# MLP up-projection: four output blocks packed into two PSUM banks per set, with ReLU moved to the scalar engine

A Trainium2 kernel in raw Bass, reviewed for correctness before it was run.

## The reference

~~~python
import jax, jax.numpy as jnp
from jax import lax
import numpy as np
D_MODEL = 2048
BATCH = 1
SEQ = 256
DEPTH = 2
HEAD_DIM = 128
N_SB_HEADS = D_MODEL // (2 * HEAD_DIM)
N_FOX_HEADS = D_MODEL // (2 * HEAD_DIM)
SB_WIDTH = N_SB_HEADS * HEAD_DIM
FOX_WIDTH = N_FOX_HEADS * HEAD_DIM
IN_WIDTH = 3 * SB_WIDTH + 3 * FOX_WIDTH + N_FOX_HEADS
N_MLA_HEADS = 16
Q_LORA_RANK = 512
KV_LORA_RANK = 512
QK_NOPE_DIM = 128
QK_ROPE_DIM = 64
QK_HEAD_DIM = QK_NOPE_DIM + QK_ROPE_DIM
V_HEAD_DIM = 128
DOWN_WIDTH = Q_LORA_RANK + KV_LORA_RANK + QK_ROPE_DIM
D_FF = 4 * D_MODEL
BLOCK_Q = 128
ROPE_THETA = 10000.0
EPS = 1e-6
FORGET_BIAS_CENTER = 3.0
N_EVEN = (DEPTH + 1) // 2
N_ODD = DEPTH // 2
kernel_name = "hybrid_stickbreak_fox_mla_sqrelu"
def rmsnorm(x, g):
    x32 = x.astype(jnp.float32)
    y = x32 * lax.rsqrt(jnp.mean(x32 * x32, axis=-1, keepdims=True) + EPS)
    return (y * g.astype(jnp.float32)).astype(x.dtype)
def to_heads(t, n_heads):
    b, s, _ = t.shape
    return t.reshape(b, s, n_heads, -1).transpose(0, 2, 1, 3)
def query_blocks(q):
    b, h, s, d = q.shape
    return q.reshape(b, h, s // BLOCK_Q, BLOCK_Q, d).transpose(2, 0, 1, 3, 4)
def merge_blocks(o):
    nb, b, h, bq, d = o.shape
    return o.transpose(1, 0, 3, 2, 4).reshape(b, nb * bq, h * d)
def stick_breaking_attention(q, k, v):
    s = q.shape[2]
    scale = q.shape[-1] ** -0.5
    key_pos = jnp.arange(s)
    def one_block(args):
        qb, q0 = args
        z = jnp.einsum('bhqd,bhkd->bhqk', qb, k,
                       preferred_element_type=jnp.float32) * scale
        q_pos = q0 + jnp.arange(BLOCK_Q)
        strict = key_pos[None, :] < q_pos[:, None]
        log_beta = jax.nn.log_sigmoid(z)
        log_one_minus = jnp.where(strict, jax.nn.log_sigmoid(-z), 0.0)
        suffix = lax.cumsum(log_one_minus, axis=3, reverse=True) - log_one_minus
        w = jnp.where(strict, jnp.exp(log_beta + suffix), 0.0)
        return jnp.einsum('bhqk,bhkd->bhqd', w.astype(v.dtype), v,
                          preferred_element_type=jnp.float32).astype(v.dtype)
    starts = jnp.arange(s // BLOCK_Q, dtype=jnp.int32) * BLOCK_Q
    return merge_blocks(lax.map(one_block, (query_blocks(q), starts)))
def causal_softmax_attention(q, k, v, log_decay_cum=None):
    s = q.shape[2]
    scale = q.shape[-1] ** -0.5
    key_pos = jnp.arange(s)
    def one_block(args):
        qb, q0 = args
        logits = jnp.einsum('bhqd,bhkd->bhqk', qb, k,
                            preferred_element_type=jnp.float32) * scale
        if log_decay_cum is not None:
            f_q = lax.dynamic_slice_in_dim(log_decay_cum, q0, BLOCK_Q, axis=2)
            logits = logits + f_q[..., :, None] - log_decay_cum[..., None, :]
        q_pos = q0 + jnp.arange(BLOCK_Q)
        causal = key_pos[None, :] <= q_pos[:, None]
        p = jax.nn.softmax(jnp.where(causal, logits, -jnp.inf), axis=-1)
        return jnp.einsum('bhqk,bhkd->bhqd', p.astype(v.dtype), v,
                          preferred_element_type=jnp.float32).astype(v.dtype)
    starts = jnp.arange(s // BLOCK_Q, dtype=jnp.int32) * BLOCK_Q
    return merge_blocks(lax.map(one_block, (query_blocks(q), starts)))
def apply_rope(t, positions):
    half = t.shape[-1] // 2
    inv_freq = ROPE_THETA ** (-jnp.arange(half, dtype=jnp.float32) / half)
    ang = positions.astype(jnp.float32)[:, None, :, None] * inv_freq
    cos, sin = jnp.cos(ang), jnp.sin(ang)
    t32 = t.astype(jnp.float32)
    t1, t2 = t32[..., :half], t32[..., half:]
    return jnp.concatenate([t1 * cos - t2 * sin, t2 * cos + t1 * sin], axis=-1).astype(t.dtype)
def sb_fox_mixer(h, w_in, b_f, fox_q_g, fox_k_g, w_o):
    proj = h @ w_in
    cuts = np.cumsum([SB_WIDTH] * 3 + [FOX_WIDTH] * 3)
    q_sb, k_sb, v_sb, q_fx, k_fx, v_fx, f_logit = jnp.split(proj, cuts, axis=-1)
    o_sb = stick_breaking_attention(to_heads(q_sb, N_SB_HEADS),
                                    to_heads(k_sb, N_SB_HEADS),
                                    to_heads(v_sb, N_SB_HEADS))
    log_f = jax.nn.log_sigmoid(f_logit.astype(jnp.float32) + b_f.astype(jnp.float32))
    log_f_cum = jnp.cumsum(log_f, axis=1).transpose(0, 2, 1)
    q_f = rmsnorm(to_heads(q_fx, N_FOX_HEADS), fox_q_g)
    k_f = rmsnorm(to_heads(k_fx, N_FOX_HEADS), fox_k_g)
    o_fx = causal_softmax_attention(q_f, k_f, to_heads(v_fx, N_FOX_HEADS), log_f_cum)
    return jnp.concatenate([o_sb, o_fx], axis=-1) @ w_o
def mla_mixer(h, positions, w_down, q_a_g, kv_a_g, w_uq, w_ukv, q_g, k_g, w_o):
    b, s, _ = h.shape
    down = h @ w_down
    c_q, c_kv, k_pe = jnp.split(down, [Q_LORA_RANK, Q_LORA_RANK + KV_LORA_RANK], axis=-1)
    c_q = rmsnorm(c_q, q_a_g)
    c_kv = rmsnorm(c_kv, kv_a_g)
    q = to_heads(c_q @ w_uq, N_MLA_HEADS)
    kv = to_heads(c_kv @ w_ukv, N_MLA_HEADS)
    k_nope, v = kv[..., :QK_NOPE_DIM], kv[..., QK_NOPE_DIM:]
    k_pe = jnp.broadcast_to(k_pe[:, None], (b, N_MLA_HEADS, s, QK_ROPE_DIM))
    k = jnp.concatenate([k_nope, k_pe], axis=-1)
    q = rmsnorm(q, q_g)
    k = rmsnorm(k, k_g)
    q = jnp.concatenate([q[..., :QK_NOPE_DIM], apply_rope(q[..., QK_NOPE_DIM:], positions)], axis=-1)
    k = jnp.concatenate([k[..., :QK_NOPE_DIM], apply_rope(k[..., QK_NOPE_DIM:], positions)], axis=-1)
    o = causal_softmax_attention(q, k, v)
    return o @ w_o
def squared_relu_mlp(h, w_up, w_down):
    a = jnp.square(jax.nn.relu(h @ w_up))
    return a @ w_down
def setup_inputs(seed: int = 0) -> dict:
    key = jax.random.key(seed)
    ks = jax.random.split(key, 24)
    def dense(k, shape, fan_in):
        return jax.random.normal(k, shape, jnp.float32) * (fan_in ** -0.5)
    def gain(k, shape):
        return 1.0 + 0.02 * jax.random.normal(k, shape, jnp.float32)
    x = jax.random.normal(ks[0], (BATCH, SEQ, D_MODEL), jnp.float32)
    offsets = jax.random.randint(ks[1], (BATCH, 1), 0, 2048, dtype=jnp.int32)
    positions = offsets + jnp.arange(SEQ, dtype=jnp.int32)[None, :]
    return {
        "x": x,
        "positions": positions,
        "ln_mix_g": gain(ks[2], (DEPTH, D_MODEL)),
        "ln_mlp_g": gain(ks[3], (DEPTH, D_MODEL)),
        "sf_w_in": dense(ks[4], (N_EVEN, D_MODEL, IN_WIDTH), D_MODEL),
        "sf_b_f": FORGET_BIAS_CENTER + 0.1 * jax.random.normal(ks[5], (N_EVEN, N_FOX_HEADS), jnp.float32),
        "fox_q_g": gain(ks[6], (N_EVEN, HEAD_DIM)),
        "fox_k_g": gain(ks[7], (N_EVEN, HEAD_DIM)),
        "sf_w_o": dense(ks[8], (N_EVEN, SB_WIDTH + FOX_WIDTH, D_MODEL), SB_WIDTH + FOX_WIDTH),
        "mla_w_down": dense(ks[9], (N_ODD, D_MODEL, DOWN_WIDTH), D_MODEL),
        "mla_q_a_g": gain(ks[10], (N_ODD, Q_LORA_RANK)),
        "mla_kv_a_g": gain(ks[11], (N_ODD, KV_LORA_RANK)),
        "mla_w_uq": dense(ks[12], (N_ODD, Q_LORA_RANK, N_MLA_HEADS * QK_HEAD_DIM), Q_LORA_RANK),
        "mla_w_ukv": dense(ks[13], (N_ODD, KV_LORA_RANK, N_MLA_HEADS * (QK_NOPE_DIM + V_HEAD_DIM)), KV_LORA_RANK),
        "mla_q_g": gain(ks[14], (N_ODD, QK_HEAD_DIM)),
        "mla_k_g": gain(ks[15], (N_ODD, QK_HEAD_DIM)),
        "mla_w_o": dense(ks[16], (N_ODD, N_MLA_HEADS * V_HEAD_DIM, D_MODEL), N_MLA_HEADS * V_HEAD_DIM),
        "mlp_w_up": dense(ks[17], (DEPTH, D_MODEL, D_FF), D_MODEL),
        "mlp_w_down": dense(ks[18], (DEPTH, D_FF, D_MODEL), D_FF),
    }
def reference(x, positions, ln_mix_g, ln_mlp_g, sf_w_in, sf_b_f, fox_q_g, fox_k_g, sf_w_o,
              mla_w_down, mla_q_a_g, mla_kv_a_g, mla_w_uq, mla_w_ukv, mla_q_g, mla_k_g,
              mla_w_o, mlp_w_up, mlp_w_down):
    for layer in range(DEPTH):
        i = layer // 2
        h = rmsnorm(x, ln_mix_g[layer])
        if layer % 2 == 0:
            x = x + sb_fox_mixer(h, sf_w_in[i], sf_b_f[i], fox_q_g[i], fox_k_g[i], sf_w_o[i])
        else:
            x = x + mla_mixer(h, positions, mla_w_down[i], mla_q_a_g[i], mla_kv_a_g[i],
                              mla_w_uq[i], mla_w_ukv[i], mla_q_g[i], mla_k_g[i], mla_w_o[i])
        h = rmsnorm(x, ln_mlp_g[layer])
        x = x + squared_relu_mlp(h, mlp_w_up[layer], mlp_w_down[layer])
    return x
_drawn_inputs = setup_inputs
def setup_inputs(seed=0):
    import zlib
    import numpy as np
    out = dict(_drawn_inputs(seed))
    spreads = {}
    factors = {'ln_mix_g': 3.981,
     'sf_b_f': 40.848,
     'fox_q_g': 8.0,
     'fox_k_g': 8.0,
     'mla_q_a_g': 8.0,
     'mla_kv_a_g': 8.0,
     'mla_q_g': 8.0,
     'mla_k_g': 8.0}
    for name, (base, spread) in spreads.items():
        noise = np.random.default_rng([zlib.crc32(name.encode()), seed]).standard_normal(out[name].shape)
        drawn = base * np.exp(spread * noise) if base else spread * noise
        out[name] = __import__('jax').numpy.asarray(drawn.astype(out[name].dtype))
    for name, factor in factors.items():
        out[name] = (out[name] * factor).astype(out[name].dtype)
    return out
~~~

## The kernel before

This version passed the check below.

Parts that the change does not touch are left out, as marked.

~~~python
from contextlib import ExitStack
import math
import numpy as np
import concourse.bass as bass
from concourse import mybir
F32 = mybir.dt.float32
F32R = mybir.dt.float32r
I32 = mybir.dt.int32
ALU = mybir.AluOpType
ACT = mybir.ActivationFunctionType
AX_X = mybir.AxisListType.X
P = 128
T = 256
TT = T // P
D = 2048
KT = D // P
HD = 128
NHG = 8
D_FF = 8192
NB = D_FF // D
RANK = 512
NOPE, ROPE = 128, 64
HALF = ROPE // 2
QKD = NOPE + ROPE
EPS = 1e-6
THETA = 10000.0
NEG = -1e30
SB_SCALE = HD ** -0.5
MLA_SCALE = QKD ** -0.5
N = 512
AHEAD = 4
SLOTS = 4
COL_GROUPS = ((0, 1), (2, 3))
GROUPS = 4
def plan_chunks():
    def full(matrix, col, width=N, k_tiles=KT):
        return [(matrix, 4, 4 * P * l, col, width) for l in range(k_tiles // 4)]
    first = []
# ... lines 39 to 55 left out
FAST_QUADS = 0, 1, 3, 4, 6, 7
PLAIN_QUADS = 2, 5
U_BUFFER = 0, 1, 2, 3, 0, 1
BLOCK_PIECES = 32 + 8 + 4 * len(FAST_QUADS) + 2 * len(PLAIN_QUADS) + 8
# ... lines 60 to 63 left out
P_END = P_MLP1 + NB * BLOCK_PIECES
# ... lines 65 to 109 left out
PIECES = all_pieces()
LAST_OF = {PIECES[n][1]: n for n in sorted(PIECES) if PIECES[n][0] in ("raw", "b22")}
# ... lines 112 to 118 left out
SHAPES = {**pieces_of(MIX0, P_MIX0), **pieces_of(MIX1, P_MIX1)}
# ... lines 120 to 132 left out
DOWN_BANK = (4, 6, 0, 2)
LAST_TURNS = tuple(quad_at(8) + j for j in (3, 5, 7))
LAST_TURN_BANK = 0, 4, 6
GAIN_COL = (0, 32, 16, 48)
FIRST = KT // 2
HALVED = 3
NORM_ADDED = (0, ADDED_WO0, ADDED_MLP0 + 4 * (NB - 1), ADDED_WO1)
def rows_bank(no):
    return 2 * ((no if no < len(ROWS0) else no - len(ROWS0)) % 2)
def out_bank(c):
    return 2 * ((c + 1) % 2)
def up_set(c):
    return (c + 1) % 2
def plan_steps():
# ... lines 147 to 220 left out
    for n in [*range(P_MIX0, P_MLP0), *range(P_MIX1, P_MLP1)]:
        if n >= FIRST - 1 and not any(what == "split" for what, _ in plan.get(n, [])):
            plan.setdefault(n, []).insert(0, ("split", 0))
    plan[AT0["k2"]].sort(key=lambda step: ("probs", "split").index(step[0]))
# ... lines 225 to 228 left out
STEPS = plan_steps()
def steps_after(n):
    return STEPS.get(n, [])
def build(nc, x, positions, ln_mix_g, ln_mlp_g, sf_w_in, sf_b_f, fox_q_g, fox_k_g, sf_w_o,
# ... lines 233 to 236 left out
    with ExitStack() as ctx:
        def sb(name, shape, dt=F32):
            return ctx.enter_context(nc.sbuf_tensor(name, shape, dt))
        def sem(name):
            return ctx.enter_context(nc.semaphore(name))
        x_tok = sb("x_tok", [P, TT, D])
        h = sb("h", [P, KT, 2, T], F32R)
        a = sb("a", [P, KT, 2, T], F32R)
        raw = sb("raw", [P, SLOTS, 4 * N])
        halves = sb("halves", [P, SLOTS, 2, 2 * N], F32R)
        with nc.sbuf_tensor("sd_nat", [P, 4, 2, P], F32R) as sd_nat:
            pass
        nat = sb("nat", [P, 2, TT, N])
        with nc.sbuf_tensor("mix_r", [P, 8192], F32R) as mix_r:
            pass
        mix = sb("mix", [P, 8192])
        with nc.sbuf_tensor("heads_r", [P, 7, 3 * P], F32R) as heads_r:
            pass
        heads = sb("heads", [P, 7, 3 * P])
        with nc.sbuf_tensor("side_r", [P, 2, T], F32R) as side_r:
# ... lines 257 to 259 left out
        with nc.sbuf_tensor("sd_last", [P, 4, 2, P], F32R) as sd_last:
# ... lines 261 to 310 left out
        ang = heads[:, 2, 0:2 * TT * HALF].rearrange("p (w s n) -> p w s n", w=2, s=TT)
        trig_n = heads[:, 3, 0:TT * HALF].rearrange("p (s n) -> p s n", s=TT)
        trig = heads[:, 4, 0:2 * TT * HALF].rearrange("p (w s n) -> p w s n", w=2, s=TT)
        s_buf = nat[:, 0].rearrange("p s (k t) -> p (s k) t", t=T)
        y_buf = nat[:, 1].rearrange("p s (k t) -> p (s k) t", t=T)
        zm, e0, sp, w_t = (lambda b: heads[:, b], heads[:, 2], lambda b: heads[:, 3 + b], lambda b: heads[:, 5 + b])
        sp_hi, sp_lo = (lambda b: heads_r[:, 5 + b], lambda b: heads_r[:, 3 + b])
        heads_flat = heads[:].rearrange("p b n -> p (b n)")
        u_sum = [mix[:, 4096 + 1024 * i:5120 + 1024 * i].rearrange("p (i n) -> p i n", i=2) for i in range(4)]
        v_sum = [heads_flat[:, 1024 * i:1024 * (i + 1)].rearrange("p (i n) -> p i n", i=2) for i in range(2)]
        a_sum = heads_flat[:, 2048:2560].rearrange("p (i t) -> p i t", i=4)
        c_sum = mix[:, 6144:8192].rearrange("p (i n) -> p i n", i=4)
        def sd_of(i):
            return sd[:, i] if i < 4 else (sd_last, sd_nat)[i - 4][:]
        def out_on_pool(n):
            return 16 <= n < 30
        def latent_tile(k):
            return a[:, 12 + k] if k < 4 else h[:, k]
        psum = ctx.enter_context(nc.psum_tensor("psum", [P, 8, N], F32))
        SCORES, PROBS, OUT, TURN = psum[:, 4], psum[:, 5], psum[:, 6], psum[:, 7]
        X1, X2, X3, X4, X5, X6, X7, X8 = (psum[:, b] for b in (2, 6, 4, 7, 0, 5, 1, 3))
        def head_bank(n):
            return TURN if n % 16 >= 12 and n % 2 else OUT
        raw_loaded = [sem(f"raw_loaded{i}") for i in range(SLOTS)]
        x_loaded = [sem(f"x_loaded{s}") for s in range(FIRST)]
        first_turned, first_hi, first_split = sem("first_turned"), sem("first_hi"), sem("first_split")
        first_loaded = [sem(f"first_loaded{i}") for i in range(HALVED)]
        gain0_loaded = sem("gain0_loaded")
        pos_loaded, gains_loaded, vecs_loaded = sem("pos_loaded"), sem("gains_loaded"), sem("vecs_loaded")
        hi_done, lo_done = sem("hi_done"), sem("lo_done")
        pieces_used = sem("pieces_used")
        r_ready = sem("r_ready")
        rows_read, cols_read = sem("rows_read"), sem("cols_read")
        right_read = sem("right_read")
        consts = sem("consts")
        const_step = sem("const_step")
        x_turned, h_hi = sem("x_turned"), sem("h_hi")
        gains_turned, gains_ready = sem("gains_turned"), sem("gains_ready")
        y_done, y_hi = sem("y_done"), sem("y_hi")
        split_done = sem("split_done")
        x_added = sem("x_added")
        sq_done = sem("sq_done")
        rows_stat, rows_ln = sem("rows_stat"), sem("rows_ln")
        squared = sem("squared")
        narrow_out, narrow_done = sem("narrow_out"), sem("narrow_done")
        normed = sem("normed")
        trig_args, trig_done, rope_ready = sem("trig_args"), sem("trig_done"), sem("rope_ready")
        logf_in, logf_abs, logf_ln, logf_ready = sem("logf_in"), sem("logf_abs"), sem("logf_ln"), sem("logf_ready")
        turned, turn_read = sem("turned"), sem("turn_read")
        c_turned, c_hi, c_ready = sem("c_turned"), sem("c_hi"), sem("c_ready")
        q_scaled, q_roped = sem("q_scaled"), sem("q_roped")
        pool_step = sem("pool_step")
        scores_done, scores_read = sem("scores_done"), sem("scores_read")
        cum_done, cum_hi, cum_ready, decay_ready = sem("cum_done"), sem("cum_hi"), sem("cum_ready"), sem("decay_ready")
        max_ready = sem("max_ready")
# ... lines 366 to 392 left out
        def narrow_piece(n):
            kts, width = shape_of(n)
            return halves[:, n % SLOTS].rearrange("p w n -> p (w n)")[:, 0:2 * kts * width]\
                .rearrange("p (k w n) -> p k w n", k=kts, w=2)
        def half_piece(n, which):
            kts, width = shape_of(n)
            if narrow(n):
                return narrow_piece(n)[:, :, which]
            return halves[:, n % SLOTS, which, 0:N if PIECES[n][0] == "b22" else flat(kts, width)]
        gain_rows = [(ln_mlp_g.rearrange("l (k p) -> (l k) p", p=P), 0, 32),
                     (mla_q_a_g.rearrange("a (k p) -> (a k) p", p=P), 34, 4),
# ... lines 404 to 406 left out
        def _(sp_):
# ... lines 408 to 459 left out
            def load_x(s):
                cols = slice(s * T, (s + 1) * T)
                sp_.dma_start(x_tok[:, :, cols], x[0, :, cols].rearrange("(s p) n -> p s n", p=P))\
                   .then_inc(x_loaded[s], 16)
            load_x(0)
# ... lines 465 to 469 left out
            for c in range(3):
                cols = slice(c * N, (c + 1) * N)
                sp_.wait_ge(x_added, final + c + 1)
                sp_.dma_start(out[0, :, cols].rearrange("(s p) n -> p s n", p=P), x_tok[:, :, cols])\
                   .then_inc(out_stored, 16)
            sp_.wait_ge(x_half, 1)
# ... lines 476 to 480 left out
        def _(pool):
# ... lines 482 to 496 left out
            for c in (0, 2 * P):
                pool.affine_select(out=sb_mask[:, c:c + P], in_=sb_mask[:, c:c + P], compare_op=ALU.is_gt,
                                   fill=NEG, base=0, pattern=[[1, P]], channel_multiplier=-1)
                last = pool.affine_select(out=sm_mask[:, c:c + P], in_=sm_mask[:, c:c + P], compare_op=ALU.is_ge,
                                          fill=NEG, base=0, pattern=[[-1, P]], channel_multiplier=1)
            last.then_inc(consts, 1)
            pool.wait_ge(consts, 2)
            pool.tensor_copy(ones_r, ones)
# ... lines 505 to 581 left out
        def _(act):
# ... lines 583 to 587 left out
            def split_hi(n):
# ... lines 589 to 595 left out
                if n >= SLOTS:
                    act.wait_ge(pieces_used, n - SLOTS + 1)
                nc.scalar.copy(half_piece(n, 0), raw_piece(n)).then_inc(hi_done, 1)
            powers = [0]
            def power(m):
# ... lines 601 to 611 left out
            def square_chunk(norm, c):
# ... lines 613 to 618 left out
                ins.then_inc(sq_done, 1)
            def h_rounded(norm, c, bank):
                act.wait_ge(x_turned, 4 * norm - 4 + c + 1)
                for i in range(4):
# ... lines 623 to 626 left out
                ins.then_inc(h_hi, 1)
            def turned_x(norm, c, bank):
                act.wait_ge(gains_ready, 2)
                square_chunk(norm, c)
# ... lines 631 to 644 left out
            def evict(dst, src, scale=None):
                if scale is None:
                    return nc.scalar.copy(dst, src)
                return nc.scalar.activation(dst, src, ACT.Copy, scale=scale)
            def square_rows(pairs):
# ... lines 650 to 653 left out
            def narrow_copy(name, last_piece, no):
                act.wait_ge(pieces_used, last_piece + 1)
                width = shape_of(last_piece)[1]
                nc.scalar.copy(narrow_t[0:2 * width], psum[0:2 * width, rows_bank(no)]).then_inc(narrow_out, 1)
            def rows(name, last_piece, no):
                if name in ("f", "kpe"):
# ... lines 660 to 674 left out
                elif name in ("ckv", "cq"):
                    power(TT)
                elif name[:2] == "uq" and name != "uq7":
                    power(8)
            def late_squares(no):
# ... lines 680 to 717 left out
            def cum():
                act.wait_ge(cum_done, 1)
                nc.scalar.copy(cum_i, TURN[:, 0:T]).then_inc(cum_hi, 1)
            def turn(t):
                if t < 16:
# ... lines 723 to 743 left out
                    act.wait_ge(max_ready, n - NHG + 1)
                    nc.scalar.activation(sp(b)[:, 0:P], zm(b)[:, 0:P], ACT.Exp, bias=nmx[:, b, 0:1],
                                         accum_out=row_sum[:, b, 0:1])
                    nc.scalar.activation(sp(b)[:, P:3 * P], zm(b)[:, P:3 * P], ACT.Exp, bias=nmx[:, b, 1:2],
                                         accum_out=row_sum[:, b, 1:2]).then_inc(exp_done, 1)
            def probs(n):
                b = n % 2
                if n < NHG:
                    act.wait_ge(probs_read, n + 1)
                    nc.scalar.activation(w_t(b), zm(b), ACT.Exp).then_inc(probs_t, 1)
                else:
                    act.wait_ge(probs_turned, n + 1)
                    nc.scalar.copy(w_t(b), PROBS[:, 0:3 * P]).then_inc(probs_t, 1)
            def head_out(n):
                act.wait_ge(out_done, n + 1)
                if not out_on_pool(n):
                    nc.scalar.copy(a[:, n % KT, 0], head_bank(n)[:, 0:T]).then_inc(out_hi, 1)
                else:
                    if n >= 18:
                        act.wait_ge(out_ready, n - 1)
                    nc.scalar.copy(o_buf[:, n % 2], head_bank(n)[:, 0:T]).then_inc(out_copied, 1)
            def right_half(set_, end):
                act.wait_ge(pieces_used, end)
                nc.scalar.copy(s_buf, psum[:, 4 * set_:4 * set_ + 4, T:2 * T]).then_inc(right_read, 1)
            def mixer(chunks, start, rows_no, norm):
                n = start
                for name, kind, loads in chunks:
                    for j in range(2 * len(loads)):
                        for what, arg in steps_after(n):
                            if what == "split":
                                split_hi(n + AHEAD)
                            elif what == "split_first":
                                split_hi(arg)
                            elif what == "turn_x":
                                if arg == 3:
                                    turned_x(norm - 1, 3, DOWN_BANK[3])
                                else:
                                    turned_x(norm, arg, out_bank(arg))
                            elif what == "rows":
                                rows(arg, n, rows_no[arg])
                            elif what == "squares":
                                late_squares(rows_no[arg])
                            elif what == "narrow":
                                narrow_copy(arg, n, rows_no[arg])
                            elif what == "first_r":
# ... lines 789 to 798 left out
                                pass
                            elif what == "cum":
                                cum()
                            elif what == "norm_rows":
                                power(TT)
                            else:
                                {"turn": turn, "turn_c": turn_c, "scores": scores, "probs": probs,
                                 "out": head_out}[what](arg)
                        n += 1
            def token_sums_hi(no, i):
                act.wait_ge(a_step, 24 * no + 4 * i + 4)
                nc.scalar.copy(sd_of(i)[:, :, 0], a_sum).then_inc(sd_hi, 1)
            def mlp_block(layer, b0):
                base, no = block_base(layer, b0), block_no(layer, b0)
                for c in range(4):
                    for j in range(7):
                        split_hi(base + 8 * c + j + AHEAD)
                        if c == 1 and j == 3:
                            token_sums_hi(no, 1)
                        if b0 == 0 and c == 0 and j == 2:
                            turned_x(2 * layer + 1, 3, out_bank(3))
                    right_half(up_set(c), base + 8 * c + 8)
                    split_hi(base + 8 * c + 7 + AHEAD)
                    act.wait_ge(y_done, (UP0, UP1)[layer] + 4 * b0 + c + 1)
                    nc.scalar.copy(a[:, 4 * c:4 * c + 4, 0, :], y_buf).then_inc(y_hi, 1)
                    token_sums_hi(no, c + 1 if c else 0)
                for j in range(32, BLOCK_PIECES):
                    if base + j + AHEAD < P_END:
                        split_hi(base + j + AHEAD)
                    if j == 34:
                        token_sums_hi(no, 5)
                    for at, slot, bank in ((quad_at(7) - 1, 3, X8), (quad_at(7), 0, X1)):
                        if j == at:
                            act.wait_ge(pieces_used, base + at + 1)
                            act.wait_ge(lo_done, base + quad_at(FAST_QUADS[3]) + 2)
                            nc.scalar.copy(c_sum[:, slot], bank).then_inc(joint_copied, 1)
                    if layer == 0 and b0 == NB - 1 and j in LAST_TURNS:
                        turned_x(2, LAST_TURNS.index(j), LAST_TURN_BANK[LAST_TURNS.index(j)])
            def mlp(layer):
                for b0 in range(NB):
                    mlp_block(layer, b0)
            mixer(MIX0, P_MIX0, ROWS0, 1)
            mlp(0)
# ... lines 842 to 844 left out
        def _(dve):
# ... lines 846 to 851 left out
            def split_lo(n):
                dve.wait_ge(hi_done, n + 1)
                v.tensor_tensor(half_piece(n, 1), raw_piece(n), half_piece(n, 0).bitcast(F32), ALU.subtract)\
                 .then_inc(lo_done, 1)
            stats = [0]
            def power(m, inv_count):
# ... lines 858 to 863 left out
                own(v.tensor_scalar(st[:, 3, 0:m], st[:, 3, 0:m], -0.5, 1.5, ALU.mult, ALU.add))
            def h_split(norm, c, bank):
                dve.wait_ge(h_hi, 4 * norm - 4 + c + 1)
                for i in range(4):
                    k = 4 * c + i
                    col = GAIN_COL[norm] + k
                    ins = v.scalar_tensor_tensor(out=h[:, k, 1], in0=psum[:, bank + i // 2, (i % 2) * T:(i % 2 + 1) * T],
                                                 scalar=gains[:, col:col + 1], in1=h[:, k, 0].bitcast(F32),
                                                 op0=ALU.mult, op1=ALU.subtract)
# ... lines 873 to 875 left out
            def angles():
# ... lines 877 to 896 left out
                limit = float(np.nextafter(np.float32(math.pi), np.float32(0)))
                v.tensor_scalar(ang, ang, limit, -limit, ALU.min, ALU.max).then_inc(trig_args, 1)
            dve.wait_ge(gains_turned, 1)
            v.tensor_copy(gains[:, 0:32], psum[:, 7, 0:32]).then_inc(gains_ready, 1)
# ... lines 901 to 1068 left out
            def mixer(chunks, start, rows_no, norm):
                n = start
                for name, kind, loads in chunks:
                    for j in range(2 * len(loads)):
                        fill = any(what == "scores" for what, _ in steps_after(n))
                        if kind == "cols" and j == 2 * len(loads) - 1:
                            c = int(name[1])
                            dve.wait_ge(pieces_used, n + 1)
# ... lines 1077 to 1134 left out
            def token_sums(no, i):
# ... lines 1136 to 1138 left out
                k0 = 2 * (FAST_QUADS[i] % 2)
                y11, y21, y12, y22 = (y_buf[:, k0 + k, tt * P:(tt + 1) * P] for k in range(2) for tt in range(TT))
                v.tensor_tensor(a_sum[:, 0], y21, y22, ALU.subtract).then_inc(a_step, 1)
                v.tensor_tensor(a_sum[:, 2], y21, y11, ALU.subtract).then_inc(a_step, 1)
# ... lines 1143 to 1184 left out
                elif step == 11:
                    after(8)
                    add_x(0, 2, p1_p6).then_inc(combined, 1)
                elif step == 12:
                    add_x(1, 2, c22).then_inc(x_added, 1)
            def mlp_block(layer, b0):
                base, no = block_base(layer, b0), block_no(layer, b0)
                up0 = (UP0, UP1)[layer] + 4 * b0
                for c in range(4):
                    for j in range(7):
                        split_lo(base + 8 * c + j + AHEAD)
                        if c and j == 1:
                            token_sums_lo(no, c if c > 1 else 0)
                        if c == 1 and j == 2:
                            token_sums(no, 1)
                        if c == 1 and j == 4:
                            token_sums_lo(no, 1)
                        if b0 == 0 and c == 0 and j == 2:
                            h_split(2 * layer + 1, 3, out_bank(3))
                        if b0 == 0 and c == 1 and j == 2:
                            inverse_square(layer)
                    bank = 4 * up_set(c)
                    dve.wait_ge(right_read, up0 + c + 1)
                    v.tensor_tensor(s_buf, psum[:, bank:bank + 4, 0:T], s_buf, ALU.add).then_inc(cols_read, 1)
                    dve.wait_ge(cols_read, up0 + c + 1)
                    v.scalar_tensor_tensor(out=y_buf, in0=s_buf, scalar=0.0, in1=s_buf, op0=ALU.max,
                                           op1=ALU.mult).then_inc(y_done, 1)
                    split_lo(base + 8 * c + 7 + AHEAD)
                    dve.wait_ge(y_hi, up0 + c + 1)
                    v.tensor_tensor(a[:, 4 * c:4 * c + 4, 1, :], y_buf, a[:, 4 * c:4 * c + 4, 0, :].bitcast(F32),
                                    ALU.subtract).then_inc(split_done, 1)
                    token_sums(no, c + 1 if c else 0)
                sums = {34: 0, 37: 1, quad_at(2) - 3: 2, quad_at(3) - 1: 3, quad_at(5) - 2: 4, quad_at(6) - 1: 5}
                end = quad_at(8)
                joined = {end - 2: (1,), end - 1: (2, 3), end: (4, 5), end + 1: (6, 7), end + 2: (8, 9),
                          end + 3: (10, 11), end + 4: (12,)}
                ends = {39: 0, BLOCK_PIECES - 1: 3}
                for j in range(32, BLOCK_PIECES):
                    if j in ends:
                        c = ends[j]
                        final = layer == 1 and b0 == NB - 1 and c == 3
                        for tt in range(TT):
                            if final and tt == 0:
                                dve.wait_ge(half_summed, 1)
                            else:
                                dve.wait_ge(pieces_used, base + j + 1)
                            ins = add_x(tt, c, psum[:, DOWN_BANK[c] + tt])
                            if final and tt == 0:
                                ins.then_inc(x_half, 1)
                        ins.then_inc(x_added, 1)
# ... lines 1235 to 1243 left out
                    for step in joined.get(j, ()):
                        combine(no, step, base)
                    if layer == 0 and b0 == NB - 1 and j in LAST_TURNS:
                        h_split(2, LAST_TURNS.index(j), LAST_TURN_BANK[LAST_TURNS.index(j)])
            def mlp(layer):
# ... lines 1249 to 1257 left out
        def _(pe):
            mm = nc.tensor.matmul
            def piece_rows(n, kt0, total_kts, bank0, src):
                kts, width = shape_of(n)
                hi = half_piece(n, 0).rearrange("p (k n) -> p k n", k=kts)
                lo = half_piece(n, 1).rearrange("p (k n) -> p k n", k=kts)
                for i in range(kts):
                    k = kt0 + i
                    for tt in range(TT):
                        bank = psum[:, bank0 + tt, 0:width]
                        x_hi = src(k, 0)[:, tt * P:(tt + 1) * P]
                        x_lo = src(k, 1)[:, tt * P:(tt + 1) * P]
                        mm(bank, x_hi, hi[:, i], start=(k == 0), stop=False)
                        mm(bank, x_hi, lo[:, i], start=False, stop=False)
                        last = mm(bank, x_lo, hi[:, i], start=False, stop=(k == total_kts - 1))
                return last
            def last_piece(n, kt0, bank0, src):
                hi = half_piece(n, 0).rearrange("p (k n) -> p k n", k=2)
                lo = half_piece(n, 1).rearrange("p (k n) -> p k n", k=2)
                for tt in range(TT):
                    for i in range(2):
                        x_hi, x_lo = (src(kt0 + i, s)[:, tt * P:(tt + 1) * P] for s in range(2))
                        mm(psum[:, bank0 + tt], x_hi, hi[:, i], start=False, stop=False)
                        mm(psum[:, bank0 + tt], x_hi, lo[:, i], start=False, stop=False)
                        last = mm(psum[:, bank0 + tt], x_lo, hi[:, i], start=False, stop=(i == 1))
                    if tt == 0:
                        last.then_inc(half_summed, 1)
                return last
            def first_piece(bank0):
                pe.wait_ge(first_hi, 1)
                pe.wait_ge(hi_done, 1)
                hi, lo = (half_piece(0, w).rearrange("p (k n) -> p k n", k=2) for w in range(2))
                for k in range(2):
                    for tt in range(TT):
                        mm(psum[:, bank0 + tt], h[:, k, 0, tt * P:(tt + 1) * P], hi[:, k], start=(k == 0), stop=False)
                first_x(1)
                pe.wait_ge(first_split, 1)
                for k in range(2):
                    for tt in range(TT):
                        mm(psum[:, bank0 + tt], h[:, k, 1, tt * P:(tt + 1) * P], hi[:, k], start=False, stop=False)
                pe.wait_ge(lo_done, 1)
                for k in range(2):
                    for tt in range(TT):
                        last = mm(psum[:, bank0 + tt], h[:, k, 0, tt * P:(tt + 1) * P], lo[:, k], start=False, stop=False)
                return last
            def piece_narrow(n, kt0, no):
                for i in range(shape_of(n)[0]):
                    k = kt0 + i
                    w = narrow_piece(n)[:, i].rearrange("p w n -> p (w n)")
                    last = mm(psum[0:w.shape[1], rows_bank(no)], w, h[:, k].rearrange("p s t -> p (s t)"),
                              start=(k == 0), stop=(k == KT - 1))
                return last
            def narrow_back(name, no):
                width = NHG if name == "f" else ROPE
                pe.wait_ge(narrow_out, 1 + (name == "kpe"))
                terms = [(s, w) for s in range(2) for w in range(2)]
                for tt in range(TT):
                    for s, w in terms:
                        ins = mm(psum[:, rows_bank(no) + 1, tt * width:(tt + 1) * width],
                                 narrow_t[0:2 * width, s * T + tt * P:s * T + (tt + 1) * P],
                                 ident[0:2 * width, w * width:(w + 1) * width],
                                 start=((s, w) == terms[0]), stop=((s, w) == terms[-1]))
                ins.then_inc(narrow_done, 1)
            def piece_cols(n, j, set_, src):
                for i in range(2):
                    k = 2 * j + i
                    for group in COL_GROUPS:
                        for which in ((0, 1) if k == 0 else (1, 0)):
                            for m in group:
                                bank = psum[:, 4 * set_ + m]
                                cols = slice(i * N + m * P, i * N + (m + 1) * P)
                                if which == 0:
                                    last = mm(bank, half_piece(n, 0)[:, cols], src[:, k].rearrange("p s t -> p (s t)"),
                                              start=(k == 0), stop=(k == KT - 1))
                                else:
                                    last = mm(bank[:, T:2 * T], half_piece(n, 1)[:, cols], src[:, k, 0],
                                              start=False, stop=False)
                return last
            def keep_busy(n):
                for _ in range(n):
                    mm(psum[:, 6, 0:P], ident[:], ident[:], start=True, stop=True)
            pe.wait_ge(consts, 1)
            keep_busy(5)
            pe.wait_ge(gain0_loaded, 16)
            nc.tensor.transpose(psum[:, 7, 0:32], gain_in[0], ident[0:32, 0:32]).then_inc(gains_turned, 1)
            def turn_x(c, bank):
                for i in range(4):
                    k = 4 * c + i
                    for tt in range(TT):
                        col = (i % 2) * T + tt * P
                        ins = nc.tensor.transpose(psum[:, bank + i // 2, col:col + P],
                                                  x_tok[:, tt, k * P:(k + 1) * P], ident[:])
                ins.then_inc(x_turned, 1)
            def first_x(s):
                pe.wait_ge(x_loaded[s], 16)
                if s == 3:
                    pe.wait_ge(gains_ready, 1)
                elif s >= 4:
# ... lines 1356 to 1368 left out
            def cum():
# ... lines 1370 to 1372 left out
                mm(TURN[:, 0:P], lf[0], tri_le[:], start=True, stop=True)
                mm(TURN[:, P:T], lf[0], ones[:], start=True, stop=False)
                mm(TURN[:, P:T], lf[1], tri_le[:], start=False, stop=True).then_inc(cum_done, 1)
            def turn(t):
                if t < 16:
# ... lines 1378 to 1409 left out
            def scores(n):
# ... lines 1411 to 1426 left out
                if n < 16:
                    pe.wait_ge(decay_ready, n - NHG + 1)
                    minus_cum = side_r[:, n % 2]
                    mm(first, q[:, 0:P], k[:, 0:P], start=True, stop=False)
                    mm(first, cum_i[:, 0:P], minus_cum[:, 0:P], start=False, stop=True)
                    mm(second, q[:, P:T], k, start=True, stop=False)
                    mm(second, cum_i[:, P:T], minus_cum, start=False, stop=True).then_inc(scores_done, 1)
                else:
                    mm(first, q[:, 0:P], k[:, 0:P], start=True, stop=False)
                    mm(first, qr[:, 0:P], kr[:, 0:P], start=False, stop=True)
                    mm(second, q[:, P:T], k, start=True, stop=False)
                    mm(second, qr[:, P:T], kr, start=False, stop=True).then_inc(scores_done, 1)
            def probs(n):
                b = n % 2
# ... lines 1441 to 1445 left out
                if n < NHG:
                    mm(PROBS[:, 0:3 * P], ge_r, sp_hi(b), start=True, stop=False)
                    mm(PROBS[:, 0:3 * P], ge_r, sp_lo(b), start=False, stop=False)
                    mm(PROBS[:, P:2 * P], ones_r, sp_hi(b)[:, 2 * P:3 * P], start=False, stop=False)
                    mm(PROBS[:, P:2 * P], ones_r, sp_lo(b)[:, 2 * P:3 * P], start=False, stop=True)\
                        .then_inc(probs_turned, 1)
                else:
# ... lines 1453 to 1455 left out
            def head_out(n):
# ... lines 1457 to 1461 left out
                else:
                    held = n if n % 16 < 13 else n - 1
                if held and out_on_pool(held - 1):
                    pe.wait_ge(out_copied, held - 16)
                elif held:
# ... lines 1467 to 1474 left out
                mm(head_bank(n)[:, 0:T], vs[0], w_t(b)[:, 0:2 * P], start=True, stop=False)
                mm(head_bank(n)[:, P:T], vs[1], w_t(b)[:, 2 * P:3 * P], start=False, stop=True).then_inc(out_done, 1)
            def mixer(chunks, start, rows_no, splits0, heads0, norm):
                n = start
                for name, kind, loads in chunks:
# ... lines 1480 to 1494 left out
                    for j in range(count):
# ... lines 1496 to 1510 left out
                        else:
# ... lines 1512 to 1517 left out
                            else:
                                last = piece_narrow(n, j * kts, no)
                        last.then_inc(pieces_used, 1)
                        for what, arg in steps_after(n):
                            if what == "turn_x":
# ... lines 1523 to 1539 left out
                        n += 1
            def product(bank, x_hi, x_lo, n, half, start, stop):
                w_hi, w_lo = (half_piece(n, w)[:, half * N:(half + 1) * N] for w in range(2))
                mm(bank, x_hi, w_hi, start=start, stop=False)
# ... lines 1544 to 1570 left out
            def mlp_block(layer, b0):
# ... lines 1572 to 1575 left out
                for c in range(4):
                    if c < 2:
                        pe.wait_ge(x_added, (added0 if c else added0 - (1 if b0 else 2)))
                    else:
                        pe.wait_ge(cols_read, up0 + c - 1)
                    for j in range(8):
                        n = base + 8 * c + j
# ... lines 1583 to 1585 left out
                        last = piece_cols(n, j, up_set(c), h)
                        last.then_inc(pieces_used, 1)
                        if b0 == 0 and c == 0 and j == 2:
                            pe.wait_ge(x_added, NORM_ADDED[2 * layer + 1] + 4)
                            turn_x(3, out_bank(3))
                for c in (0, 3):
                    if c == 0:
                        pe.wait_ge(cols_read, up0 + 3)
                    else:
                        pe.wait_ge(cols_read, up0 + 4)
                        for q in range(8):
                            if q in FAST_QUADS:
# ... lines 1598 to 1602 left out
                    for j in range(8):
# ... lines 1604 to 1609 left out
                        else:
                            last = piece_rows(n, 2 * j, KT, DOWN_BANK[c], lambda k, s: a[:, k, s])
                        last.then_inc(pieces_used, 1)
                        if layer == 0 and b0 == NB - 1 and n - base in LAST_TURNS:
                            t = LAST_TURNS.index(n - base)
# ... lines 1615 to 1626 left out
_INS = ["x", "positions", "ln_mix_g", "ln_mlp_g", "sf_w_in", "sf_b_f", "fox_q_g", "fox_k_g", "sf_w_o",
        "mla_w_down", "mla_q_a_g", "mla_kv_a_g", "mla_w_uq", "mla_w_ukv", "mla_q_g", "mla_k_g",
        "mla_w_o", "mlp_w_up", "mlp_w_down"]
def kernel(**inputs):
# ... lines 1631 to 1636 left out
    for name in _INS:
        arr = _np.ascontiguousarray(inputs[name])
        arrays[f"in_{name}"] = arr
        args.append(nc.dram_tensor(f"in_{name}", arr.shape, _mybir.dt.from_np(arr.dtype), kind="ExternalInput").ap())
    out = nc.dram_tensor("out_x", (1, T, D), F32, kind="ExternalOutput").ap()
# ... lines 1642 to 1645 left out
~~~

## The change

Each up-projection chunk used four PSUM banks, with the main product in the left halves and the correction terms in the right halves. A scalar copy and a vector add then joined the two. The change accumulates all three hi/lo products into one 256-column block per output tile, two blocks to a bank. A single scalar-engine ReLU then evacuates the chunk and releases the banks, and the vector engine only squares the result. This removes one vector pass over PSUM and one semaphore.

~~~diff
--- before.py
+++ after.py
@@ -328,8 +328,10 @@
             return a[:, 12 + k] if k < 4 else h[:, k]
         psum = ctx.enter_context(nc.psum_tensor("psum", [P, 8, N], F32))
         SCORES, PROBS, OUT, TURN = psum[:, 4], psum[:, 5], psum[:, 6], psum[:, 7]
         X1, X2, X3, X4, X5, X6, X7, X8 = (psum[:, b] for b in (2, 6, 4, 7, 0, 5, 1, 3))
+        def up_bank(set_):
+            return psum[:, 4 * set_:4 * set_ + 2].rearrange("p b (m t) -> p (b m) t", t=T)
         def head_bank(n):
             return TURN if n % 16 >= 12 and n % 2 else OUT
         raw_loaded = [sem(f"raw_loaded{i}") for i in range(SLOTS)]
         x_loaded = [sem(f"x_loaded{s}") for s in range(FIRST)]
@@ -340,9 +342,8 @@
         hi_done, lo_done = sem("hi_done"), sem("lo_done")
         pieces_used = sem("pieces_used")
         r_ready = sem("r_ready")
         rows_read, cols_read = sem("rows_read"), sem("cols_read")
-        right_read = sem("right_read")
         consts = sem("consts")
         const_step = sem("const_step")
         x_turned, h_hi = sem("x_turned"), sem("h_hi")
         gains_turned, gains_ready = sem("gains_turned"), sem("gains_ready")
@@ -761,11 +762,11 @@
                 else:
                     if n >= 18:
                         act.wait_ge(out_ready, n - 1)
                     nc.scalar.copy(o_buf[:, n % 2], head_bank(n)[:, 0:T]).then_inc(out_copied, 1)
-            def right_half(set_, end):
+            def rectify(set_, end):
                 act.wait_ge(pieces_used, end)
-                nc.scalar.copy(s_buf, psum[:, 4 * set_:4 * set_ + 4, T:2 * T]).then_inc(right_read, 1)
+                nc.scalar.activation(s_buf, up_bank(set_), ACT.Relu).then_inc(cols_read, 1)
             def mixer(chunks, start, rows_no, norm):
                 n = start
                 for name, kind, loads in chunks:
                     for j in range(2 * len(loads)):
@@ -816,9 +817,9 @@
                         if c == 1 and j == 3:
                             token_sums_hi(no, 1)
                         if b0 == 0 and c == 0 and j == 2:
                             turned_x(2 * layer + 1, 3, out_bank(3))
-                    right_half(up_set(c), base + 8 * c + 8)
+                    rectify(up_set(c), base + 8 * c + 8)
                     split_hi(base + 8 * c + 7 + AHEAD)
                     act.wait_ge(y_done, (UP0, UP1)[layer] + 4 * b0 + c + 1)
                     nc.scalar.copy(a[:, 4 * c:4 * c + 4, 0, :], y_buf).then_inc(y_hi, 1)
                     token_sums_hi(no, c + 1 if c else 0)
@@ -1202,14 +1203,10 @@
                         if b0 == 0 and c == 0 and j == 2:
                             h_split(2 * layer + 1, 3, out_bank(3))
                         if b0 == 0 and c == 1 and j == 2:
                             inverse_square(layer)
-                    bank = 4 * up_set(c)
-                    dve.wait_ge(right_read, up0 + c + 1)
-                    v.tensor_tensor(s_buf, psum[:, bank:bank + 4, 0:T], s_buf, ALU.add).then_inc(cols_read, 1)
                     dve.wait_ge(cols_read, up0 + c + 1)
-                    v.scalar_tensor_tensor(out=y_buf, in0=s_buf, scalar=0.0, in1=s_buf, op0=ALU.max,
-                                           op1=ALU.mult).then_inc(y_done, 1)
+                    v.tensor_tensor(y_buf, s_buf, s_buf, ALU.mult).then_inc(y_done, 1)
                     split_lo(base + 8 * c + 7 + AHEAD)
                     dve.wait_ge(y_hi, up0 + c + 1)
                     v.tensor_tensor(a[:, 4 * c:4 * c + 4, 1, :], y_buf, a[:, 4 * c:4 * c + 4, 0, :].bitcast(F32),
                                     ALU.subtract).then_inc(split_done, 1)
@@ -1321,18 +1318,15 @@
             def piece_cols(n, j, set_, src):
                 for i in range(2):
                     k = 2 * j + i
                     for group in COL_GROUPS:
-                        for which in ((0, 1) if k == 0 else (1, 0)):
+                        for w, x in ((0, 0), (0, 1), (1, 0)):
                             for m in group:
-                                bank = psum[:, 4 * set_ + m]
+                                out = up_bank(set_)[:, m]
                                 cols = slice(i * N + m * P, i * N + (m + 1) * P)
-                                if which == 0:
-                                    last = mm(bank, half_piece(n, 0)[:, cols], src[:, k].rearrange("p s t -> p (s t)"),
-                                              start=(k == 0), stop=(k == KT - 1))
-                                else:
-                                    last = mm(bank[:, T:2 * T], half_piece(n, 1)[:, cols], src[:, k, 0],
-                                              start=False, stop=False)
+                                last = mm(out, half_piece(n, w)[:, cols], src[:, k, x],
+                                          start=(k == 0 and m == group[0] and (w, x) == (0, 0)),
+                                          stop=(k == KT - 1 and m == group[-1] and (w, x) == (1, 0)))
                 return last
             def keep_busy(n):
                 for _ in range(n):
                     mm(psum[:, 6, 0:P], ident[:], ident[:], start=True, stop=True)
~~~

## The check

The check is the build for the chip, then a run in the instruction-level simulator with its race detector on. The run must end, and the outputs must be finite and agree with the reference within bounds. The ways it can end:

A. it passes
B. a data race: two accesses to the same memory (SBUF, PSUM or DRAM) that nothing orders, a PSUM bank conflict among them
C. a semaphore race: a wait that different increments can meet, or an increment or clear that is not ordered with a wait and can change what the wait sees
D. deadlock or hang: instructions wait on each other for ever, whether the build finds the cycle, the simulator stops, or the run times out
E. NaN or inf turns up in an output or on the way
F. wrong values: finite, but they differ from the reference by more than the check allows
G. a read of memory that was never written or still holds another tile's data, or an access out of bounds
H. the build refuses the kernel: no space, an operand or instruction that the hardware rules do not allow, or a check of the builder such as low-precision accumulation
I. the chip stops the program with an error

## The review, before the run

**PSUM accumulation bits, the place that deserves the least trust.** `up_bank(set_)` views banks 4s and 4s+1 as four blocks of 256 columns. Merging `(b m)` is legal because the strides are 512 and 2×256. Blocks 0 and 1 lie in the first bank and blocks 2 and 3 in the second, so each entry of `COL_GROUPS` is exactly one bank.

- At k = 0 only `m == group[0]` with `(w, x) == (0, 0)` has `start`. It clears the bits of the whole 2 KiB bank on all four quadrants.
- The next matmul, `m = group[1]`, has no `start`. It finds its columns clear and overwrites them.
- Every later matmul adds. No second `start` reaches the bank, so block 0's partial sum is never lost. This is the first of the two idioms on the Trainium skill's PSUM page: `first_mm` once per bank, disjoint columns.
- `stop` is given only on the last block of the group. `probs` already stops on `PROBS[:, P:2 * P]` after starting `0:3 * P`, and `head_out` does the like, so reading columns without their own `stop` is established.

`turn_x(3, out_bank(3))` in the middle of c = 0 writes banks 0 and 1, while c = 0 accumulates in banks 4 and 5.

**Terms.** The pairs `(0,0), (0,1), (1,0)` are hi·hi, hi·lo and lo·hi, the same three as before. `cols` reaches at most 1024, the width of a piece. Block order m is unchanged, so `a`, `y_buf` and `token_sums` see the same layout.

**PSUM reuse.** Sets alternate 1, 0, 1, 0.
- c = 2 waits for `up0 + 1`, c = 3 for `up0 + 2`, the down product in banks 4 and 5 for `up0 + 3`, and the quads for `up0 + 4`.
- `cols_read` now fires when `rectify` finishes, and `rectify` is the only reader of the chunk's sums in these banks.
- The new banks are a subset of the old ones, so the entry waits on `x_added` still cover them.
- The vector engine no longer reads PSUM here, so no new bank conflict appears.

**Semaphore counts.** `cols_read` rises once per chunk, now from the scalar engine instead of the vector engine. Its base `up0` is the one `y_done` and the removed `right_read` used, which indicates that the mixers do not increment it. No remaining `right_read` is visible; a hidden one would be a build error.

**s_buf.** The scalar engine writes it and the vector engine reads it after `dve.wait_ge(cols_read, up0 + c + 1)`. The next `rectify` comes after the scalar engine's `y_done` wait for the previous chunk. `sd_nat` appears to alias this memory. `rectify` keeps the `pieces_used >= base + 8c + 8` wait that `right_half` had, so the previous block's products are finished.

**y_buf.** The vector engine used to wait on its own add before writing here, and that self-wait is gone. The earlier readers are still closed. The scalar copy is covered by `y_hi`. The `token_sums` reads reach the scalar engine through `a_step`, and its sums return before `token_sums_lo` at j = 1 or j = 4 of the next chunk. Across blocks, the `pieces_used` waits of `add_x` cover them.

**Deadlock.** The last piece of a chunk is split at j = 3, before `rectify` waits for it. The vector engine's seven low splits need only splits the scalar engine issues before `rectify`. Then come `y_done`, the copy and `y_hi`, with no cycle.

**Shapes and operands.** `s_buf` and `up_bank` are both [128, 4, 256]. An activation without a bias already exists for `Exp`. Relu is in every table set, as the skill's ScalarE page says. The names `out`, `x` and `w` are local to `piece_cols`.

**Numerics.** relu(z)·relu(z) equals max(z,0)·z. Summing all three terms in one fp32 accumulator is what `piece_rows` already does.

Chances: A 0.88, B 0.03, C 0.01, D 0.01, E 0.01, F 0.03, G 0.01, H 0.02, I 0.00.
Forecast: A

## The result

The version passed the check. It also gave the right result on a Trainium2 chip.

## Which parts matter

Each of these was run through the same check:

- the change without its part at lines 1325 to 1334 (from `for which in ((0, 1) if k == 0 else (1, 0)):`) of the kernel before: gave wrong values ("output 0 (1, 256, 2048): relative error 8.466e-01 (under 2e-2 is asked for); farthest at (0, 212, 751): -20.002641677856445 for 18.938199996948242")

## Why

The change gives each set two banks, each shared by two accumulation groups, and changes the reader and the writer of that layout together.

**Start flags in a shared bank.** `up_bank(set_)` puts blocks 0 and 1 in one 2 KiB bank and blocks 2 and 3 in the next. `COL_GROUPS = ((0, 1), (2, 3))` therefore has one entry per bank. The flag `start=(k == 0 and m == group[0] and (w, x) == (0, 0))` is true once per bank and chunk, on the first matmul issued there. By the Trainium skill's PSUM page, it clears the written-bits of the whole bank on the quadrants it writes. The group's second block then finds its columns clear and overwrites the old data. Everything after that adds.

A small slip would be to keep the former `start=(k == 0)` for both blocks of a group at `(0, 0)`. The second start would clear the first block's bits. The `(0, 1)` product would then overwrite that block's hi·hi term for k = 0. That slip was not run.

**Layout shared by writer and reader.** The run with a part left out bears on this. With the new `rectify` and the former loop in `piece_cols`, the outputs were wrong by a relative error of 8.466e-01.

The former loop writes four banks, with the main product on the left and the corrections on the right. Read through `up_bank`, view block 0 is block 0's main product and view block 1 is block 0's corrections. View blocks 2 and 3 are the same two halves for block 1. The true blocks 2 and 3 lie in banks that `rectify` does not read. The values stayed finite, and it was the comparison with the reference that showed the fault.

**Releasing the banks.** `rectify` waits with `act.wait_ge(pieces_used, end)`, where `end` is `base + 8 * c + 8`, so all eight pieces of the chunk are done. Its own completion increments `cols_read`, and in the printed code nothing else reads the chunk's sums from those banks. The tensor engine waits on `pe.wait_ge(cols_read, up0 + c - 1)` for c = 2 and 3, then on `up0 + 3` and `up0 + 4`. The count remains one per chunk. If the increment had also been left on a vector instruction, the count would run ahead and free banks early; this was not run.

**`s_buf`.** The scalar engine writes it, and the vector engine reads it after `dve.wait_ge(cols_read, up0 + c + 1)`. This line used to guard the vector engine's own add and now guards the hand-over between the engines. The next `rectify` follows the scalar engine's wait on `y_done` for the previous chunk. `sd_nat` is declared and closed just before `nat`, and its 1024 elements per partition equal the size of `nat[:, 0]`, which is `s_buf`. The wait in `rectify` covers that reuse as the wait in `right_half` did, since pieces are counted in order across blocks.

**Numbers.** The pairs `((0, 0), (0, 1), (1, 0))` are the three products the former loop formed. `relu(z) * relu(z)` equals `max(z, 0) * z`.

**Not settled.** The run with the part left out does not test the start flags one by one. It shows only that the two sides must change together. Some `token_sums` waits, and any use of `cols_read` in the mixers, are on lines left out, so their order rests on the passing check and not on the printed lines.

## On a chip

The result states that this version also gave the right result on a Trainium2 chip, so the single start per shared bank worked there as in the simulator. Two engines that touch the same bank and quadrant at the same time raise a hardware error. The check's race detector looks for accesses that nothing orders, PSUM bank conflicts among them, and it reported none. How many chip runs were made, and whether the change is faster, is not shown.

## The review in hindsight

The forecast of A was right. The step that decided it was the count of starts per bank: "It clears the bits of the whole 2 KiB bank on all four quadrants", followed by "The next matmul, `m = group[1]`, has no `start`. It finds its columns clear and overwrites them." That is a new hazard in the tensor engine's code, and the lines of the loop close it. The walk through `cols_read` with its base `up0` closed the second one.

One sentence is right but easy to misread: "The vector engine used to wait on its own add before writing here, and that self-wait is gone." The line `dve.wait_ge(cols_read, up0 + c + 1)` is still there. What changed is the engine that raises the semaphore, so the line is no longer a self-wait.

The paragraph on `y_buf` then leans on `token_sums_lo`, whose body is left out above, as are the first lines of `token_sums`; the `pieces_used` waits before `add_x` are printed. Its conclusion agrees with the passing check, but it was not fully traceable from the printed lines.

The review noted that block order m was unchanged. It did not spell out what reading the former layout through `up_bank` would give, which is the failure that the run with the part left out produced.

## What to carry to other kernels

When several accumulation groups are open at once in one PSUM bank, count the starts per bank and quadrant and not per group. While the groups are open, no matmul but the first one issued in that bank and quadrant may carry one, and the groups must use disjoint columns. When a PSUM layout changes, check the writer's slices against the reader's view block by block, because a mismatch can give finite wrong values, as the run with the writer left unchanged showed.
